# A change to a kernel

A Trainium2 kernel in raw Bass. Each change is traced through the code before it is run; then its result is given, and at the end why.

## The inputs

From the reference program:

~~~python
D_MODEL = 1024
BATCH = 1
SEQ = 512
DEPTH = 1
N_META = 16
CHUNK = 64
META_PAD = (-N_META) % CHUNK
DN_HEADS = 8
DN_DK = 128
DN_DV = 128
DN_QK = DN_HEADS * DN_DK
DN_VW = DN_HEADS * DN_DV
DN_CONV = 5
SC_WIDTH = 1024
SC_CONV = 3
D_FF = -(-8 * D_MODEL // (3 * 256)) * 256
RMS_EPS = 1e-6
L2_EPS = 1e-6
SPLIT_SIZES = [DN_QK, DN_QK, DN_VW, DN_VW, 2 * DN_HEADS, 2 * DN_HEADS,
               SC_WIDTH, SC_WIDTH, SC_WIDTH, D_MODEL, D_MODEL]
W_IN_COLS = sum(SPLIT_SIZES)
SPLIT_POINTS = list(np.cumsum(SPLIT_SIZES)[:-1].tolist())
DEPTH_2 = 2
EPS_RMS = 1e-6
EPS_LN = 1e-5
W_CONV = D_MODEL
CONV_K = 31
W_POOL = D_MODEL
POOL_WINDOWS = (2, 4, 8, 16)
POOL_GROUPS = len(POOL_WINDOWS)
POOL_GW = W_POOL // POOL_GROUPS
W_EVEN_IN = 3 * W_CONV + 2 * W_POOL
W_EVEN_MIX = W_CONV + W_POOL
LRU_HEADS = 12
LRU_HD = 128
W_LRU = LRU_HEADS * LRU_HD
LRU_CONV_K = 4
LRU_C = 8.0
N_EVEN = (DEPTH_2 + 1) // 2
N_ODD = DEPTH_2 // 2
_drawn_inputs = setup_inputs
def setup_inputs(seed=0):
    out = dict(first_inputs(seed))
    for name, value in second_inputs(seed + 1).items():
        if name != "x":
            out[name + "_2"] = value
    return out
def setup_inputs(seed=0):
    import zlib
    import numpy as np
    out = dict(_drawn_inputs(seed))
    spreads = {}
    factors = {'dn_norm_w': 7.421,
     'norm2_w': 3.879,
     'norm_even_2': 4.611,
     'conv_a_b_2': 8.0,
     'ln_a_g_2': 8.0,
     'ln_a_b_2': 33.067,
     'pool_b_2': 8.0,
     'norm_odd_2': 6.127,
     'b_rg_2': 64.0,
     'b_ig_2': 47.006,
     'final_norm_2': 7.984,
     'conv_c_b_2': 8.0}
    for name, (base, spread) in spreads.items():
        noise = np.random.default_rng([zlib.crc32(name.encode()), seed]).standard_normal(out[name].shape)
        drawn = base * np.exp(spread * noise) if base else spread * noise
        out[name] = __import__('jax').numpy.asarray(drawn.astype(out[name].dtype))
    for name, factor in factors.items():
        out[name] = (out[name] * factor).astype(out[name].dtype)
    return out
~~~

## The kernel

This version passes the check below. Parts that the changes do not touch are left out, as marked.

~~~python
from contextlib import ExitStack
import numpy as np
import concourse.bass as bass
from concourse import mybir
F32 = mybir.dt.float32
F32R = mybir.dt.float32r
BF16 = mybir.dt.bfloat16
ALU = mybir.AluOpType
ACT = mybir.ActivationFunctionType
P = 128
D = 1024
KT = D // P
SEQ = 512
# ... lines 14 to 16 left out
H = 8
CH = 128
NCH = SEQ // CH
NB = NCH + 1
# ... lines 21 to 46 left out
PARAMS = [("norm1", KT, 1), ("cq", H, 5), ("ck", H, 5), ("cv", H, 5), ("sc", KT, 3), ("dnn", 1, 1),
          ("norm2", KT, 1), ("fin1", KT, 1), ("even", KT, 1), ("ca", KT, 31), ("cab", KT, 1),
          ("lng", KT, 1), ("lnb", KT, 1), ("pb", KT, 1), ("psc", KT, 1), ("odd", KT, 1), ("cc", LT, 4),
          ("ccb", LT, 1), ("brg", LT, 1), ("big", LT, 1), ("lam", LT, 1), ("fin2", KT, 1)]
PAR = {}
NPAR = 0
for _name, _n, _k in PARAMS:
    PAR[_name] = (NPAR, _n, _k)
    NPAR += _n * _k
NPAR_PAD = NPAR + (-NPAR) % 8
CONSTS = ["ident", "ones", "ones128", "mean1024", "mean128", "uf", "vf", "ub", "vb", "nf", "nb"]
# ... lines 58 to 60 left out
SIDE = {1: [("ba", 0)], 2: [("bat", 0)], 3: [("gd", 0)], 4: [("dk", 0)], 5: [("kt", 0)], 6: [("n2", 0)],
        9: [("pg", 0)], 10: [("pk", 0)], 11: [("pg", 1)], 12: [("pk", 1)], 13: [("pg", 2), ("kt", 1)], 14: [("pk", 2), ("n2", 1)],
# ... lines 63 to 66 left out
class Signal:
    def __init__(self, sem, **parts):
        self.sem, self.base, n = sem, {}, 0
        for name, count in parts.items():
            self.base[name] = n
            n += count
    def at(self, part, n):
        return self.sem, self.base[part] + n
class Mark:
    def __init__(self, sem):
        self.sem = sem
    def at(self, n):
        return self.sem, n + 1
def build(nc, a, out):
    ctx = ExitStack()
    with ctx:
        def sem(name):
            return ctx.enter_context(nc.semaphore(name))
        start = nc.sbuf_base + (-nc.sbuf_base) % 32
        top = [start]
        def at(name, shape, offset, dt=F32):
            return nc.alloc_sbuf_tensor_at(name, shape, dt, offset=offset)
# ... lines 89 to 99 left out
        par = put("par", [P, NPAR_PAD])
        cf = put("cf", [P, len(CONSTS), P])
        small = put("small", [P, 128])
# ... lines 103 to 112 left out
        k_tok = z("k_tok", [P, 2, NCH, HG, P], 50688)
        v_tok = z("v_tok", [P, 2, NCH, HG, P], 67072)
# ... lines 115 to 121 left out
        n2 = z("n2", [P, NB, H], tb + 1600)
# ... lines 123 to 129 left out
        W = 103680
# ... lines 131 to 141 left out
        ksq = z("ksq", [P, NCH * HG, P], W2 + 4224)
# ... lines 143 to 159 left out
        zero = z("zero", [P, 344], W + 10560)
# ... lines 161 to 198 left out
        ps = ctx.enter_context(nc.psum_tensor("ps", [P, 8, 512], F32))
        def cmat(name):
            return cf[:, CIDX[name], :]
        def pcol(name, tile, tap=0):
            o, n, k = PAR[name]
            return par[:, o:o + n * k].rearrange("p (n k) -> p n k", k=k)[:, tile, tap:tap + 1]
        def row(i, n=SEQ, off=0):
            return tmp[:, i, off:off + n]
        def pair(v):
            return v.rearrange("p (b n) -> p b n", b=2)
        eps_col = small[:, 124:125]
        eps128_col = small[:, 125:126]
        eps5_col = small[:, 126:127]
        lam2 = small[:, 0:12]
        lamc = small[:, 112:124]
# ... lines 214 to 223 left out
        ss = Signal(sem("s_ss"), n1=1, q=H, z=H, n2=1, n3=2, mu=1, va=1, n4=1, fin=1)
        pg = Signal(sem("s_pg"), ba=1, bat=1, dk=1)
        ev = Signal(sem("s_ev"), z=KT, sc=KT, bsc=KT, bdn=KT, gu=FT, glu=KT, bval=KT,
                    agate=KT, bgate=KT, xr=LT, lru=2 * LT, lgate=LT)
        si = Signal(sem("s_si"), t=3 * H)
        rt = Signal(sem("s_rt"), n1=1, q=H, z=H, n2=1, n3=2, va=1, n4=1, lru=1, fin=1)
        sq = Signal(sem("s_sq"), n1=KT, q=H, z=H, out=KT, down=2 * KT, va=KT, mix=KT, lout=KT)
        hi = Signal(sem("s_rnd"), n1=KT, sc=KT, bdn=KT, n2=KT, gu=FT, n3=KT, bval=KT, bgate=KT, n4=KT,
                    xr=LT, lgate=LT)
        au = Signal(sem("s_au"), u=KT)
        ahi = Signal(sem("s_ahi"), a=KT)
# ... lines 235 to 242 stand in the diff
        ln = Signal(sem("s_ln"), su=KT, mu=1, c=KT, n=KT, a=KT)
# ... lines 244 to 250 stand in the diff
        zhi, zlo = Signal(sem("s_zhi"), z=KT), Signal(sem("s_zlo"), z=KT)
        alo = Signal(sem("s_alo"), a=KT)
        nr = Signal(sem("s_nr"), q=H)
        pz = Signal(sem("s_pz"), st=1, oT=1)
        m_gr, m_kk, m_qk, m_kt, m_ktm, m_vt, m_vtm = (Mark(sem(f"m_{n}")) for n in ("gr", "kk", "qk", "kt", "ktm", "vt", "vtm"))
        m_arg, m_a, m_p, m_kte, m_vte, m_vme, m_nc, m_sub = (Mark(sem(f"m_{n}")) for n in ("arg", "a", "p", "kte", "vte", "vme", "nc", "sub"))
# ... lines 257 to 295 left out
        def cell(tab, n, c, h0, count, width):
            return tab[0:n, c, h0:h0 + count].unsqueeze(2).to_broadcast([n, count, width])
# ... lines 298 to 308 left out
        def dve_bat(e):
            e.wait_ge(*pg.at("bat", 1))
            e.wait_ge(*hh.at("n1", KT))
# ... lines 312 to 314 left out
            dt = small[:, 16:32].unsqueeze(1).to_broadcast([P, NB, 16])
            e.tensor_copy(beta[:], ba[:, :, 0:16]).then_inc(dg.sem, 1)
            e.tensor_tensor(t0, ba[:, :, 16:32], dt, ALU.add).then_inc(dg.sem, 1)
            e.wait_ge(*dg.at("ch", 1))
            e.tensor_scalar(t[1], t[0], -1.0, None, ALU.mult).then_inc(dg.sem, 1)
            e.wait_ge(*dg.at("ch", 2))
            e.tensor_tensor(t[1], t[1], t[0], ALU.min).then_inc(dg.sem, 1)
        def dve_gd(e):
            t = [tmpc[:, i, :] for i in range(4)]
            t0 = t[0].rearrange("p (c n) -> p c n", c=NB)
            ea = small[:, 32:48].unsqueeze(1).to_broadcast([P, NB, 16])
            e.wait_ge(*ga.at("ex", 1))
            n = log1p(e, dg, "ch", 3, t[1], t[2], t[3])
            e.scalar_tensor_tensor(t[0], t[0], 0.0, t[1], ALU.max, ALU.add).then_inc(dg.sem, 1)
            e.wait_ge(*dg.at("ch", n + 1))
            e.wait_ge(*ga.at("eA", 1))
            e.scalar_tensor_tensor(gdec[:], t0, -1.0, ea, ALU.mult, ALU.mult).then_inc(dg.sem, 1)
            for _ in range(20 - n - 2):
                e.sem_inc(dg.sem, 1)
        def pe_pg(e, x):
            hf, h0, c = pair_of(x)
            for d in range(2):
# ... lines 337 to 342 left out
                for u in range(HG):
                    g = gdec[:, c, d * H + h0 + u:d * H + h0 + u + 1].to_broadcast([P, P])
                    mm = e.matmul(bankv(6 + d, P, P)[:, u], g, cmat("ub" if d else "uf"), start=True, stop=True)
# ... lines 346 to 359 left out
        def dve_pg(e, x):
            hf, h0, c = pair_of(x)
            for d in range(2):
                m = 2 * x + d
                e.wait_ge(*m_gr.at(m))
                if m < 2:
                    e.wait_ge(*lo.at("n1", KT))
                spilled(e, s_pP, m)
                for u in range(HG):
                    v = e.scalar_tensor_tensor(dec[:, d, u], bankv(6 + d, P, P)[:, u], gcol[:, c, d * H + h0 + u:d * H + h0 + u + 1],
                                               cmat("nb" if d else "nf"), ALU.subtract, ALU.add)
                v.then_inc(m_arg.sem, 1)
        def act_pg(e, x):
            for d in range(2):
                m = 2 * x + d
                e.wait_ge(*m_arg.at(m))
                if x == 0:
                    e.wait_ge(*lo.at("n1", KT))
# ... lines 378 to 430 left out
        def sub_part(e, hf, part):
# ... lines 432 to 445 left out
            for j in range(first, last):
# ... lines 447 to 449 left out
                e.tensor_tensor(prd, blk[:, j + 1:, j:j + 1].to_broadcast([P, k, w]), inv[:, j:j + 1, 0:w].to_broadcast([P, k, w]),
# ... lines 451 to 464 left out
        def pe_kt(e, hf):
            for i in range(HG):
# ... lines 467 to 470 left out
                elif hf:
                    e.wait_ge(*rt.at("q", HG))
                for c in range(NCH):
                    mm = e.transpose(ps[:, 4 + i % 2, c * P:(c + 1) * P], kT[:, h, toks(c + 1)], cmat("ident"))
                mm.then_inc(m_kt.sem, 1)
            e.wait_ge(*m_kte.at(HG * hf + 2))
            for i in range(HG):
                mm = e.transpose(ps[0:META, 4, i * P:(i + 1) * P], kT[:, HG * hf + i, 0:META], cmat("ident"))
            mm.then_inc(m_ktm.sem, 1)
        def dve_kt(e, hf):
            for i in range(HG):
                e.wait_ge(*m_kt.at(HG * hf + i))
                e.tensor_copy(k_tok[:, hf, :, i, :], ps[:, 4 + i % 2, :].rearrange("p (c n) -> p c n", c=NCH)).then_inc(m_kte.sem, 1)
        def act_kt(e, hf):
            e.wait_ge(*m_ktm.at(hf))
            e.wait_ge(*hh.at("n1", KT))
# ... lines 487 to 494 left out
        def dve_n2(e, hf):
            h = slice(HG * hf, HG * hf + HG)
            e.wait_ge(*m_ksq.at(2 * hf + 1))
            e.wait_ge(*dg.at("n2", 1))
            e.tensor_reduce(n2[:, 1:NB, h], ksq[:].rearrange("p (c u) m -> p c u m", u=HG), mybir.AxisListType.X, ALU.add).then_inc(m_nc.sem, 1)
            e.tensor_reduce(n2[0:META, 0, h], ksq_m[0:META], mybir.AxisListType.X, ALU.add).then_inc(m_nc.sem, 1)
            e.wait_ge(*m_nc.at(4 * hf + 1))
            e.tensor_scalar(n2[:, :, h], n2[:, :, h], 1e-6, None, ALU.add).then_inc(m_nc.sem, 1)
            e.wait_ge(*m_nc.at(4 * hf + 2))
            e.reciprocal(rn[:, :, h], n2[:, :, h]).then_inc(dg2.sem, 1)
# ... lines 505 to 510 left out
        def act_nk(e, hf):
            h = slice(HG * hf, HG * hf + HG)
            e.wait_ge(*m_nc.at(4 * hf + 2))
            e.activation(nk[:, :, h], n2[:, :, h], ACT.Sqrt).then_inc(m_nk.sem, 1)
        def pe_vt(e, p):
            for i in range(2):
                h = 2 * p + i
                e.wait_ge(*si.at("t", tile_of("v", h) + 1))
                if p == 0:
                    e.wait_ge(*m_mc.at(3))
                    e.wait_ge(*rt.at("q", H))
# ... lines 522 to 525 left out
                for c in range(NCH):
                    mm = e.transpose(ps[:, 4 + i, c * P:(c + 1) * P], vT[:, h, toks(c + 1)], cmat("ident"))
                mm.then_inc(m_vt.sem, 1)
            e.wait_ge(*m_vte.at(2 * p))
            for i in range(2):
                mm = e.transpose(ps[0:META, 4, i * P:(i + 1) * P], vT[:, 2 * p + i, 0:META], cmat("ident"))
            mm.then_inc(m_vtm.sem, 1)
        def dve_vt(e, p):
# ... lines 534 to 541 left out
            for i in range(2):
                h = 2 * p + i
                e.wait_ge(*m_vt.at(h))
                e.tensor_tensor(v_tok[:, h // HG, :, h % HG, :], ps[:, 4 + i, :].rearrange("p (c n) -> p c n", c=NCH),
                                nk[:, 1:NB, h:h + 1].to_broadcast([P, NCH, P]), ALU.mult).then_inc(m_vte.sem, 1)
# ... lines 547 to 549 left out
        def pe_mg(e):
            e.wait_ge(*rt.at("q", H))
            e.wait_ge(*m_kme.at(1))
            for h in range(H):
                g = gdec[0:META, 0, h:h + 1].to_broadcast([META, META])
                e.matmul(ps[0:META, 4, h * META:(h + 1) * META], g, cmat("uf")[0:META, 0:META], start=True, stop=True)
# ... lines 556 to 560 left out
        def dve_mg(e):
# ... lines 562 to 564 left out
            e.tensor_tensor(m_dec[0:META], m_dec[0:META], cmat("nf")[0:META, 0:META].unsqueeze(1).to_broadcast([META, H, META]), ALU.add).then_inc(m_mc.sem, 1)
# ... lines 566 to 578 left out
        def dve_msub(e):
# ... lines 580 to 585 left out
            for j in range(META - 1):
# ... lines 587 to 589 left out
                e.tensor_tensor(prd, blk[:, j + 1:, j:j + 1].to_broadcast([H, k, w]), inv[:, j:j + 1, 0:w].to_broadcast([H, k, w]), ALU.mult).then_inc(m_ms.sem, 1)
# ... lines 591 to 631 left out
        def blocks(t, odd):
            return t[:].rearrange("p u (n two b) -> p u two n b", two=2, b=BLK)[:, :, odd]
# ... lines 634 to 818 left out
        def act_on_sq(e, h):
            if h >= 2:
                e.wait_ge(*ss.at("z", h - 1))
# ... lines 822 to 826 left out
        def pe_on(e, h):
            e.wait_ge(*sq.at("z", h + 1))
            if h >= 2:
                e.wait_ge(*rt.at("z", h - 1))
            else:
                e.wait_ge(*ev.at("z", KT))
            e.matmul(ps[:, 6 + h % 2, :], cmat("mean128"), on_sq[h // HG][:, h % 2, :], start=True, stop=True).then_inc(ss.sem, 1)
        def act_on_rt(e, h):
            e.wait_ge(*ss.at("z", h + 1))
            if h >= 2:
                e.wait_ge(*dv.at("z", 2 * (h - 2) + 1))
            e.activation(on_r[h // HG][:, h % 2, :], ps[:, 6 + h % 2, :], ACT.Sqrt, bias=eps_col).then_inc(rt.sem, 1)
        def dve_on(e, h):
            r = on_r[h // HG][:, h % 2, :]
            e.wait_ge(*rt.at("z", h + 1))
            e.reciprocal(r, r).then_inc(rc.sem, 1)
            e.wait_ge(*rc.at("z", h + 1))
            e.scalar_tensor_tensor(oT[:, h, :], oT[:, h, :], pcol("dnn", 0), r, ALU.mult, ALU.mult).then_inc(dv.sem, 1)
# ... lines 845 to 862 left out
        def conv_step(e, k, t):
# ... lines 864 to 866 left out
            w = pcol("ca", k, TAPS - 1 - t)
            if t == 0:
                return e.tensor_scalar(acc, u_in[:, k, :], w, pcol("cab", k), ALU.mult, ALU.add)
# ... lines 870 to 878 left out
        def log1p(e, sig, part, n, y, t1, t2):
# ... lines 880 to 882 left out
            e.reciprocal(t2, t1).then_inc(sig.sem, 1)
# ... lines 884 to 902 left out
        def sp_program(e):
# ... lines 904 to 911 left out
            for n in range(len(TILES) + 1):
                if n < len(TILES):
                    load_unit(e, n + RAW)
                if n == 3:
                    e.wait_ge(*dg.at("zero", 1))
                    for t in (d_x, d_y):
                        e.dma_start(bass.AP(tensor=t, offset=0, ap=[[8256, P], [344, 24], [1, 344]]), zero[:].unsqueeze(1).to_broadcast([P, 24, 344])).then_inc(s_zf, 16)
# ... lines 919 to 943 left out
                    load_unit(e, BASE["z"] + RAW + 2 * (q - 4))
                    load_unit(e, BASE["z"] + RAW + 2 * (q - 4) + 1)
            for u in range(BASE["z"] + RAW + KT, NU):
                load_unit(e, u)
            for k in range(0, KT, 2):
# ... lines 949 to 954 stand in the diff
            e.wait_ge(s_cst, 64)
            e.wait_ge(*ad.at("n1", KT - 1))
            for b, (t0, t1) in enumerate(BOTH):
                mm = e.matmul(ps[:, 4 + b, 0:HALF], cmat("mean1024"), cacc[:, 0, t0:t1], start=True, stop=True)
            mm.then_inc(ss.sem, 1)
            for n in range(len(TILES) + 1):
                if n < len(TILES):
                    if n == 0:
                        e.wait_ge(*dg.at("halo", 4))
                    if n >= 2:
                        e.wait_ge(*cv.at("t", 4 * (n - 1)))
                    gemm(e, n, [ps[:, 2 * (n % 2) + v, 0:HALF + 4] for v in range(2)], TAP5, hp_hi, hp_lo, K8,
                         ready=(lambda k: lo.at("n1", k + 1)) if n == 0 else None).then_inc(s_pe, 1)
                i = query(n - 2)
                if i is not None:
                    e.wait_ge(*sq.at("q", i + 1))
                    if i >= 1:
                        e.wait_ge(*rt.at("q", i))
# ... lines 973 to 975 left out
                    for v in range(2):
                        mm = e.matmul(ps[:, 4 + v, 0:HALF], cmat("ones128"), sqv[:, i % 2, v * HALF:(v + 1) * HALF], start=True, stop=True)
                    mm.then_inc(ss.sem, 1)
                for task, arg in SIDE.get(n, ()):
                    if task == "ba":
                        e.wait_ge(*dg.at("wlo", 1))
# ... lines 982 to 987 left out
                    if task == "bat":
                        e.wait_ge(*ga.at("bac", 1))
                        for c in range(NB):
                            t0 = META + (c - 1) * CH if c else 0
                            mm = e.transpose(ps[:, 6, 32 * c:32 * c + 32], ba_f[:, t0:t0 + P], cmat("ident")[0:32, 0:32])
                        mm.then_inc(pg.sem, 1)
                    if task == "dk":
                        e.wait_ge(*dg.at("ch", 20))
                        for i, mats in enumerate((("uf", "ub"), ("vf", "vb"), ("ones", "ones"))):
                            for d in range(2):
                                e.matmul(decays()[:, i, 1:NB, d * H:(d + 1) * H], cmat(mats[d]), gdec[:, 1:NB, d * H:(d + 1) * H], start=True, stop=True)
                            mm = e.matmul(decays()[:, i, 0, :], cmat(mats[0])[0:META, :], gdec[0:META, 0, :], start=True, stop=True)
# ... lines 1000 to 1066 left out
                gemm(e, BASE["bdn"] + 2 * j + 1, [ps[:, 2 * (j % 2) + 1, :]], ALL, od_hi, od_lo, K8,
                     ready=(lambda k: zlo.at("z", k + 1)) if j == 0 else None).then_inc(s_pe, 1)
            e.wait_ge(*dv.at("bdn", 2 * 7 + 1))
            for j in range(KT):
                if j >= 4:
                    e.wait_ge(*dv.at("out", j - 3))
# ... lines 1073 to 1079 stand in the diff
                    e.wait_ge(*ev.at("gu", j - 1))
                gemm(e, BASE["gu"] + 2 * j, [ps[:, 2 * (j % 2), :]], TOK, h_hi, h_lo, K8,
                     ready=(lambda k: lo.at("n2", k + 1)) if j == 0 else None).then_inc(s_pe, 1)
                if j >= 2:
                    e.wait_ge(*dv.at("gu", j - 1))
                gemm(e, BASE["gu"] + 2 * j + 1, [ps[:, 2 * (j % 2) + 1, :]], TOK, h_hi, h_lo, K8).then_inc(s_pe, 1)
            e.wait_ge(*dv.at("gu", FT))
            for j in range(KT):
                if j >= 4:
                    e.wait_ge(*dv.at("down", j - 3))
                for p, (k0, n) in enumerate(((0, 8), (8, 8), (16, 6))):
# ... lines 1091 to 1098 stand in the diff
                    e.wait_ge(*dv.at("glu", j - 1))
                gemm(e, BASE["glu"] + 2 * j, [ps[:, 2 * (j % 2), :]], TOK, h_hi, h_lo, K8,
                     ready=(lambda k: lo.at("n3", k + 1)) if j == 0 else None).then_inc(s_pe, 1)
                if j >= 2:
                    e.wait_ge(*ev.at("glu", j - 1))
                gemm(e, BASE["glu"] + 2 * j + 1, [ps[:, 2 * (j % 2) + 1, :]], TOK, h_hi, h_lo, K8).then_inc(s_pe, 1)
# ... lines 1105 to 1122 left out
            for j in range(KT):
                e.wait_ge(*(ev.at("bgate", j - 3) if j >= 4 else ev.at("agate", j + 5)))
                gemm(e, BASE["bgate"] + j, [ps[:, j % 4, :]], TOK, h_hi, h_lo, K8).then_inc(s_pe, 1)
                if j == 1:
                    e.wait_ge(*ln.at("su", KT))
                    e.matmul(ps[:, 4, :], cmat("mean1024"), row(6), start=True, stop=True).then_inc(ss.sem, 1)
                if j == 2:
                    e.wait_ge(*ad.at("va", KT))
                    e.matmul(ps[:, 5, :], cmat("mean1024"), row(7), start=True, stop=True).then_inc(ss.sem, 1)
            e.wait_ge(*ev.at("bgate", KT))
            for j in range(KT):
                if j >= 4:
                    e.wait_ge(*dv.at("mix", j - 3))
                gemm(e, BASE["mix"] + 2 * j, [ps[:, j % 4, :]], ALL, mx_hi, mx_lo, K8, True, False,
                     ready=(lambda k: alo.at("a", k + 1)) if j == 0 else None).then_inc(s_pe, 1)
# ... lines 1138 to 1144 stand in the diff
                    e.wait_ge(*ev.at("xr", j - 3))
# ... lines 1146 to 1152 stand in the diff
                for q in range(3):
                    for g in range(2):
                        mm = gemm(e, BASE["lru"] + j, [ps[:, 2 * q + g, :]], ALL, xc_hi, xc_lo, [(2 * q + g, 3 * j + q)],
                                  ready=lambda k: lo.at("xr", k + 1))
                mm.then_inc(s_pe, 1)
            for j in range(LT):
                e.wait_ge(*(ev.at("lgate", j - 3) if j >= 4 else ev.at("lru", 2 * LT)))
                gemm(e, BASE["lgate"] + j, [ps[:, j % 4, :]], TOK, h_hi, h_lo, K8).then_inc(s_pe, 1)
            e.wait_ge(*ev.at("lgate", LT))
            for j in range(KT):
                if j >= 4:
                    e.wait_ge(*dv.at("lout", j - 3))
                gemm(e, BASE["lout"] + 2 * j, [ps[:, j % 4, :]], ALL, xc_hi, xc_lo, K8, True, False,
                     ready=(lambda k: lo.at("lgate", k + 1)) if j == 0 else None).then_inc(s_pe, 1)
# ... lines 1167 to 1173 stand in the diff
            for k in range(KT):
                e.wait_ge(s_x[k // 2], 16)
                if k > 2:
                    e.wait_ge(*ad.at("n1", k - 2))
                e.activation(cacc[:, 0, :] if k == 0 else sqv[:, k % 2, :], x_in[:, k, :], ACT.Square).then_inc(sq.sem, 1)
            round_unit(e, 0)
# ... lines 1180 to 1182 left out
            e.wait_ge(*ss.at("n1", 1))
            e.activation(pair(rrow[:]), ps[:, 4:6, 0:HALF], ACT.Sqrt, bias=eps_col).then_inc(rt.sem, 1)
            for k in range(KT):
                e.wait_ge(*hh.at("n1", k + 1))
                e.activation(h_hi[:, k, :], hf0[:, k % 2, :], ACT.Copy).then_inc(hi.sem, 1)
            for n in range(len(TILES) + 2):
                if n < len(TILES):
# ... lines 1190 to 1195 left out
                    e.activation(pair(cacc[:, n % 2, :]), ps[:, b:b + 2, 0:HALF], ACT.Copy, scale=pcol(QKV[what][0], h)).then_inc(m_tap.sem, 1)
# ... lines 1197 to 1201 left out
                if i is not None:
                    e.wait_ge(*si.at("t", n))
                    e.wait_ge(*ad.at("n1", KT - 1))
                    if i >= 2:
                        e.wait_ge(*ss.at("q", i - 1))
                    e.activation(sqv[:, i % 2, :], qT[:, h, :], ACT.Square).then_inc(sq.sem, 1)
                i = query(n - 2)
                if i is not None:
                    e.wait_ge(*ss.at("q", i + 1))
                    if i >= 2:
                        e.wait_ge(*nr.at("q", i - 1))
                    e.activation(pair(rbuf[:, i % 2, :]), ps[:, 4:6, 0:HALF], ACT.Sqrt, bias=eps128_col).then_inc(rt.sem, 1)
                for task, arg in SIDE.get(n, ()):
# ... lines 1215 to 1217 left out
                    if task == "bat":
                        e.wait_ge(*dg.at("b", 1))
                        e.activation(beta[:], beta[:], ACT.Sigmoid).then_inc(ga.sem, 1)
                        e.activation(small[:, 32:48], small[:, 0:16], ACT.Exp).then_inc(ga.sem, 1)
                        e.wait_ge(*dg.at("ch", 3))
# ... lines 1223 to 1229 left out
                    if task == "n2":
# ... lines 1231 to 1313 left out
            e.wait_ge(*lo.at("bdn", KT))
            for j in range(KT):
                round_unit(e, BASE["out"] + j + 2)
                e.wait_ge(*dv.at("out", j + 1))
                if j >= 3:
# ... lines 1319 to 1325 stand in the diff
            for j in range(FT + 1):
                if j < FT:
                    round_unit(e, BASE["gu"] + 2 * j + 2)
                    e.wait_ge(s_pe, BASE["gu"] + 2 * j + 1)
                    if j >= 2:
# ... lines 1331 to 1337 left out
            e.wait_ge(*dg.at("lam", 3))
            e.activation(row(1, LT), row(1, LT), ACT.Exp).then_inc(ga.sem, 1)
            for j in range(KT):
                for p in range(3):
                    round_unit(e, BASE["down"] + 3 * j + p + 2)
                e.wait_ge(*dv.at("down", j + 1))
                if j >= 3:
                    e.wait_ge(*ad.at("down", 2 * (j - 2)))
# ... lines 1346 to 1354 stand in the diff
            for j in range(KT):
                round_unit(e, BASE["glu"] + 2 * j + 2)
                round_unit(e, BASE["glu"] + 2 * j + 3)
                e.wait_ge(s_pe, BASE["glu"] + 2 * j + 2)
                if j >= 2:
# ... lines 1360 to 1375 left out
            for j in range(KT + 1):
# ... lines 1377 to 1385 left out
                if j == 1:
                    for k in range(KT):
                        e.wait_ge(*ln.at("c", k + 1))
                        if k >= 2:
                            e.wait_ge(*ad.at("va", k - 1))
                        e.activation(row(4 + k % 2), uc[:, k, :], ACT.Square).then_inc(sq.sem, 1)
                if j == 2:
                    e.wait_ge(*ss.at("va", 1))
                    e.activation(row(7), ps[:, 5, :], ACT.Sqrt, bias=eps5_col).then_inc(rt.sem, 1)
                if 3 <= j <= 6:
                    for k in (2 * j - 6, 2 * j - 5):
                        e.wait_ge(*ln.at("n", k + 1))
                        e.activation(uc[:, k, :], uc[:, k, :], ACT.Silu, bias=pcol("lnb", k), scale=pcol("lng", k)).then_inc(au.sem, 1)
# ... lines 1399 to 1404 left out
            for j in range(KT):
                round_unit(e, BASE["mix"] + 2 * j + 2)
                round_unit(e, BASE["mix"] + 2 * j + 3)
                e.wait_ge(*dv.at("mix", j + 1))
                if j >= 3:
# ... lines 1410 to 1416 stand in the diff
            e.wait_ge(*lo.at("n4", KT))
            e.wait_ge(*zr.at("xr", 2))
            for j in range(LT + 1):
                if j < LT:
                    round_unit(e, BASE["xr"] + j + 2)
# ... lines 1422 to 1428 left out
            for j in range(4):
                round_unit(e, BASE["lru"] + j + 2)
                e.wait_ge(s_pe, BASE["lru"] + j + 1)
                for q in range(3):
# ... lines 1433 to 1435 left out
                    e.activation(row(q), ps[:, 2 * q, :], ACT.Sigmoid, bias=pcol("brg", c)).then_inc(ev.sem, 1)
                    if j >= 1:
                        e.wait_ge(*dv.at("lru", 3 * (j - 1) + q + 1))
                    e.activation(row(3 + q), ps[:, 2 * q + 1, :], ACT.Sigmoid, bias=pcol("big", c)).then_inc(ev.sem, 1)
# ... lines 1440 to 1447 left out
            e.activation(rt_t[:], hs[:], ACT.Sqrt, scale=-1.0).then_inc(rt.sem, 1)
# ... lines 1449 to 1460 left out
            for j in range(KT):
                round_unit(e, BASE["lout"] + 2 * j + 2)
                round_unit(e, BASE["lout"] + 2 * j + 3)
                e.wait_ge(*dv.at("lout", j + 1))
                if j >= 3:
# ... lines 1466 to 1472 stand in the diff
                e.memset(t[:, :, T1 + 2:T1 + 4].bitcast(F32), 0.0).then_inc(dg.sem, 1)
            e.memset(n2[:], 1.0).then_inc(dg.sem, 1)
            e.memset(zero[:], 0.0).then_inc(dg.sem, 1)
            for k in range(1, KT):
                e.wait_ge(*sq.at("n1", k + 1))
                if k > 1:
                    e.wait_ge(*ad.at("n1", k - 1))
# ... lines 1480 to 1483 left out
            e.wait_ge(*rt.at("n1", 1))
            e.reciprocal(rrow[:], rrow[:]).then_inc(rc.sem, 1)
            e.wait_ge(*rc.at("n1", 1))
            for k in range(KT):
                if k > 1:
                    e.wait_ge(*lo.at("n1", k - 1))
                e.scalar_tensor_tensor(hf0[:, k % 2, :], x_in[:, k, :], pcol("norm1", k), rrow[:], ALU.mult, ALU.mult).then_inc(hh.sem, 1)
            e.wait_ge(*ga.at("wba", 1))
            e.tensor_tensor(wba_lo[:], wba[:], wba_hi[:].bitcast(F32), ALU.subtract).then_inc(dg.sem, 1)
            for n in range(len(TILES) + 1):
                i = query(n - 3)
                if i is not None:
                    e.wait_ge(*rt.at("q", i + 1))
                    e.reciprocal(rbuf[:, i % 2, :], rbuf[:, i % 2, :]).then_inc(rc.sem, 1)
                for task, arg in SIDE.get(n, ()):
# ... lines 1499 to 1504 left out
                    if task == "n2":
# ... lines 1506 to 1522 left out
                if n < len(TILES):
# ... lines 1524 to 1526 left out
                    for t in range(1, 5):
                        if t > 1:
                            e.wait_ge(*cv.at("t", 4 * n + t - 1))
                        e.scalar_tensor_tensor(acc, ps[:, b:b + 2, t:t + HALF], pcol(QKV[what][0], h, t), acc, ALU.mult, ALU.add).then_inc(cv.sem, 1)
# ... lines 1531 to 1557 left out
            for j in range(KT):
# ... lines 1559 to 1567 left out
                e.tensor_scalar(v, row(1, SEQ, 3), pcol("sc", j), None, ALU.mult).then_inc(cv.sem, 1)
                for t in (1, 2):
                    e.wait_ge(*cv.at("sc", 5 * j + 1 + t))
                    e.scalar_tensor_tensor(v, row(1, SEQ, 3 + t), pcol("sc", j, t), v, ALU.mult, ALU.add).then_inc(cv.sem, 1)
# ... lines 1572 to 1588 left out
            for j in range(KT + 1):
                if j < KT:
                    e.wait_ge(s_pe, BASE["out"] + j + 1)
                    e.tensor_tensor(x[:, j, :], x_res[:, j, :], ps[:, j % 4, :], ALU.add).then_inc(dv.sem, 1)
                if j >= 2:
                    e.wait_ge(*sq.at("out", j))
                    if j >= 3:
# ... lines 1596 to 1607 stand in the diff
                if j >= 2:
                    e.wait_ge(*lo.at("gu", j - 1))
                e.tensor_tensor(row(2 + j % 2), row(j % 2), ps[:, 2 * (j % 2) + 1, :], ALU.mult).then_inc(dv.sem, 1)
            e.wait_ge(*lo.at("gu", FT))
            o = PAR["lam"][0]
            t = [row(r, LT) for r in range(4)]
            e.tensor_scalar(t[0], par[:, o:o + LT], -1.0, None, ALU.mult).then_inc(dg.sem, 1)
            e.wait_ge(*dg.at("lam", 1))
            e.tensor_scalar(t[1], t[0], -1.0, None, ALU.mult).then_inc(dg.sem, 1)
            e.wait_ge(*dg.at("lam", 2))
            e.tensor_tensor(t[1], t[1], t[0], ALU.min).then_inc(dg.sem, 1)
            e.wait_ge(*ga.at("lam", 1))
            n = log1p(e, dg, "lam", 3, t[1], t[2], t[3])
            e.scalar_tensor_tensor(t[0], t[0], 0.0, t[1], ALU.max, ALU.add).then_inc(dg.sem, 1)
# ... lines 1622 to 1627 stand in the diff
                    e.tensor_tensor(x[:, j, :], x[:, j, :], ps[:, j % 4, :], ALU.add).then_inc(dv.sem, 1)
                if j >= 2:
                    e.wait_ge(*sq.at("down", 2 * j))
                    if j >= 3:
# ... lines 1632 to 1655 stand in the diff
                e.wait_ge(*dv.at("glu", j // 2 + 1))
                conv_steps(e, 16 * j, 16)
            for r in range(4):
                e.memset(row(r, 16), 0.0).then_inc(zr.sem, 1)
            e.wait_ge(*zr.at("bval", 4))
            e.wait_ge(*dv.at("glu", KT))
            n = 0
            for j in range(KT):
# ... lines 1664 to 1675 left out
                cnt = small[:, 48 + 16 * (j // 2):64 + 16 * (j // 2)]
# ... lines 1677 to 1681 left out
            for j in range(4):
                e.wait_ge(s_pe, BASE["pool"] + j + 1)
                for o in range(2):
                    e.tensor_scalar(yb[:, 2 * j + o, :], ps[:, 2 * (j % 2) + o, :], pcol("pb", 2 * j + o), pcol("psc", 2 * j + o), ALU.add, ALU.mult).then_inc(dv.sem, 1)
# ... lines 1686 to 1688 left out
            for j in range(KT):
# ... lines 1690 to 1701 left out
                if j == 1:
                    e.wait_ge(*ss.at("mu", 1))
# ... lines 1704 to 1707 left out
                    for k in range(KT):
                        e.wait_ge(*sq.at("va", k + 1))
                        if k:
                            e.wait_ge(*ad.at("va", k))
# ... lines 1712 to 1714 left out
                if j == 2:
                    e.wait_ge(*rt.at("va", 1))
                    e.reciprocal(row(7), row(7)).then_inc(rc.sem, 1)
                    e.wait_ge(*rc.at("va", 1))
# ... lines 1719 to 1726 left out
            for j in range(KT + 1):
                if j < KT:
                    e.wait_ge(s_pe, BASE["mix"] + 2 * j + 2)
                    e.tensor_tensor(x[:, j, :], x[:, j, :], ps[:, j % 4, :], ALU.add).then_inc(dv.sem, 1)
                if j >= 2:
                    e.wait_ge(*sq.at("mix", j))
                    if j >= 3:
# ... lines 1734 to 1745 stand in the diff
            e.wait_ge(*zr.at("xr", 2))
            for j in range(LT):
                e.wait_ge(*ev.at("xr", j + 1))
                e.tensor_scalar(xc[:, j, :], row(j % 2), pcol("cc", j), pcol("ccb", j), ALU.mult, ALU.add).then_inc(cv.sem, 1)
                for t in range(1, 4):
                    e.wait_ge(*cv.at("xr", 4 * j + t))
                    e.scalar_tensor_tensor(xc[:, j, :], row(j % 2, SEQ, t), pcol("cc", j, t), xc[:, j, :], ALU.mult, ALU.add).then_inc(cv.sem, 1)
# ... lines 1753 to 1756 left out
            e.wait_ge(*rt.at("lru", 1))
# ... lines 1758 to 1774 left out
            for j in range(KT + 1):
                if j < KT:
                    e.wait_ge(s_pe, BASE["lout"] + 2 * j + 2)
                    e.tensor_tensor(x[:, j, :], x[:, j, :], ps[:, j % 4, :], ALU.add).then_inc(dv.sem, 1)
                if j >= 2:
                    e.wait_ge(*sq.at("lout", j))
                    if j >= 3:
# ... lines 1782 to 1791 stand in the diff
            for k in range(KT):
                e.wait_ge(*hi.at("n1", k + 1))
                e.tensor_tensor(h_lo[:, k, :], hf0[:, k % 2, :], h_hi[:, k, :].bitcast(F32), ALU.subtract).then_inc(lo.sem, 1)
            e.memset(st[:, 1], 0.0).then_inc(pz.sem, 1)
            for n in range(len(TILES) + 1):
# ... lines 1797 to 1799 left out
                if i is not None:
                    e.wait_ge(*rc.at("q", i + 1))
# ... lines 1802 to 1847 left out
            for k in range(KT):
                e.wait_ge(*hi.at("n2", k + 1))
# ... lines 1850 to 1860 left out
            for k in range(KT):
                e.wait_ge(*hi.at("n3", k + 1))
# ... lines 1863 to 1885 left out
            for k in range(KT):
                e.wait_ge(*hi.at("n4", k + 1))
# ... lines 1888 to 1918 left out
def weight_stream(i):
# ... lines 1920 to 1928 left out
    mix, odd, lo = tiles_of(f["w_out_even_2"][0]), tiles_of(f["w_in_odd_2"][0]), tiles_of(f["w_out_odd_2"][0])
    rg, ig = f["w_rg_2"][0], f["w_ig_2"][0]
    s = {
# ... lines 1932 to 1940 left out
        "xr": list(odd[:LT]), "lru": [[w[3 * g + q] for q in range(3) for w in (rg, ig)] for g in range(4)],
        "lgate": list(odd[LT:]), "lout": [lo[t, k:k + 8] for t in range(KT) for k in (0, 8)],
    }
    return units_of([u for name, n in UNITS for u in s[name]])
def params(i):
    src = {"norm1": "norm1_w", "sc": "sc_conv_w", "dnn": "dn_norm_w", "norm2": "norm2_w", "fin1": "final_norm_w",
           "even": "norm_even_2", "ca": "conv_a_w_2", "cab": "conv_a_b_2", "lng": "ln_a_g_2", "lnb": "ln_a_b_2",
           "pb": "pool_b_2", "psc": "pool_scale_2", "odd": "norm_odd_2", "cc": "conv_c_w_2", "ccb": "conv_c_b_2",
           "brg": "b_rg_2", "big": "b_ig_2", "lam": "lru_lambda_2", "fin2": "final_norm_2"}
    out = np.zeros((P, NPAR_PAD), np.float32)
    for name, n, k in PARAMS:
# ... lines 1952 to 1954 left out
        else:
            v = np.asarray(i[src[name]])
        o = PAR[name][0]
        out[:, o:o + n * k] = v.reshape(k, n, P).transpose(2, 1, 0).reshape(P, n * k)
    return out
def constants():
    r = np.arange(P)
    row, col = r[:, None], r[None, :]
    one = np.ones((P, P), np.float32)
    m = {"ident": row == col, "ones": one, "ones128": one * P, "mean1024": one / D, "mean128": one / P,
         "uf": row <= col, "vf": row > col, "ub": row >= col, "vb": row < col}
    m["nf"], m["nb"] = NEG * (row > col), NEG * (row < col)
    return np.stack([m[n].astype(np.float32) for n in CONSTS], 1)
def kernel(**inputs):
# ... lines 1969 to 1972 left out
    small = np.ones((P, 128), np.float32)
    small[:, 124:127] = [EPS, P * EPS, 1e-5]
    small[:, 0:16] = i["A_log"].reshape(1, 16)
    small[:, 16:32] = i["dt_bias"].reshape(1, 16)
    for g, w in enumerate(POOLW):
        small[:, 48 + 16 * g:64 + 16 * g] = 1.0 / np.minimum(np.arange(1, 17), w)
    wba = np.zeros((P, KT, P), np.float32)
    wba[:, :, 0:32] = i["w_in"][0][:, 4 * D:4 * D + 32].reshape(KT, P, 32).transpose(1, 0, 2)
    arrays = {
# ... lines 1982 to 1984 left out
        "par": params(i), "cf": constants(), "small": small,
# ... lines 1986 to 1993 left out
~~~

## The check

Each version is built for the chip and then run in the instruction-level simulator with its race detector on. The run must end, and the outputs must be finite and agree with the reference within bounds. A version can fail by a data race, a semaphore race, a deadlock, NaN or inf, wrong values, a read of memory that it has not written, or a refusal by the build. The simulator fills memory that was never written with NaN and refuses most reads of bytes that still belong to an earlier tile.

## Change 1, to the kernel above

~~~diff
--- before.py
+++ after.py
@@ -235,8 +235,9 @@
         ga = Signal(sem("s_ga"), wba=1, bac=1, sig=1, eA=1, ex=1, dk=3, lam=1)
         te = Signal(sem("s_te"), te=2 * LT)
         ad = Signal(sem("s_ad"), n1=KT - 1, out=KT - 1, down=2 * KT - 2, va=KT, mix=KT - 1, lout=KT - 1)
-        rc = Signal(sem("s_rc"), n1=1, q=H, z=H, n2=1, n3=4, va=1, n4=1, fin=1)
+        rc = Signal(sem("s_rc"), n1=1, q=H, z=H, n2=1, n3=5, va=1, n4=1, fin=1)
         hh = Signal(sem("s_hh"), n1=KT, n2=KT, n3=KT, n4=KT, fin=KT)
+        tb_ = Signal(sem("s_spread"), n2=1, n3=2, n4=1, fin=1)
         x0 = Signal(sem("s_fin1x"), x0=KT)
         cv = Signal(sem("s_cv"), t=12 * H, sc=5 * KT, xr=4 * LT)
         cl = Signal(sem("s_cl"), c=KT * (TAPS + 1))
@@ -244,7 +245,7 @@
         dv = Signal(sem("s_dv"), z=2 * KT, bsc=KT, bdn=2 * KT, out=KT, gu=FT, down=KT, glu=KT, pool=2 * 4, bgate=KT,
                     mix=KT, lru=LT, lgate=6 * LT, lout=KT)
         dp = Signal(sem("s_dp"), p=sum(j // 2 + 4 for j in range(KT)))
-        dg = Signal(sem("s_dg"), halo=4, n2=1, zero=1, wlo=1, b=1, ch=20, lam=20)
+        dg = Signal(sem("s_dg"), halo=4, n2=1, zero=1, wlo=1, b=1, ch=20, lam=20, g2=1)
         zr = Signal(sem("s_zr"), sc=1, bval=4, xr=2)
         lo = Signal(sem("s_rem"), n1=KT, sc=KT, bdn=KT, n2=KT, gu=FT, n3=KT, bval=KT, bgate=KT, n4=KT,
                     xr=LT, lgate=LT)
@@ -949,6 +950,14 @@
                 e.wait_ge(*hh.at("fin", k + 2))
                 e.dma_start(out[:, k:k + 2, :], x[:, k:k + 2, :]).then_inc(s_out, 16)
             e.wait_ge(s_out, 16 * KT // 2)
+        def pe_cols(e, src, col):
+            for c in range(NCH):
+                mm = e.matmul(ps[:, 4, col + c:col + c + 1], src[:, c * P:(c + 1) * P], cmat("mean1024")[:, 0:1], start=True, stop=True)
+            return mm
+        def pe_spread(e, bank, col):
+            for c in range(NCH):
+                mm = e.matmul(ps[:, bank, c * P:(c + 1) * P], small[:, col + c:col + c + 1].to_broadcast([P, P]), cmat("ident"), start=True, stop=True)
+            return mm
         def pe_program(e):
             for q in range(XP):
                 e.wait_ge(s_x[q], 16)
@@ -1073,7 +1082,9 @@
                 gemm(e, BASE["out"] + j, [ps[:, j % 4, :]], ALL, me_hi, me_lo, K8,
                      ready=(lambda k: lo.at("bdn", k + 1)) if j == 0 else None).then_inc(s_pe, 1)
             e.wait_ge(*ad.at("out", KT - 1))
-            e.matmul(ps[:, 4, :], cmat("mean1024"), row(4), start=True, stop=True).then_inc(ss.sem, 1)
+            pe_cols(e, row(4), 0).then_inc(ss.sem, 1)
+            e.wait_ge(*rc.at("n2", 1))
+            pe_spread(e, 5, 16).then_inc(tb_.sem, 1)
             e.wait_ge(*dv.at("out", KT))
             for j in range(FT):
                 if j >= 2:
@@ -1091,8 +1102,11 @@
                     gemm(e, BASE["down"] + 3 * j + p, [ps[:, j % 4, :]], ALL, y_hi, y_lo, [(t, k0 + t) for t in range(n)], p == 0, p == 2,
                          ready=(lambda k: lo.at("gu", k + 1)) if j == 0 else None).then_inc(s_pe, 1)
             e.wait_ge(*ad.at("down", 2 * KT - 2))
-            e.matmul(ps[:, 4, :], cmat("mean1024"), row(7), start=True, stop=True).then_inc(ss.sem, 1)
-            e.matmul(ps[:, 5, :], cmat("mean1024"), row(4), start=True, stop=True).then_inc(ss.sem, 1)
+            pe_cols(e, row(7), 0).then_inc(ss.sem, 1)
+            pe_cols(e, row(4), 4).then_inc(ss.sem, 1)
+            e.wait_ge(*rc.at("n3", 5))
+            pe_spread(e, 5, 32).then_inc(tb_.sem, 1)
+            pe_spread(e, 6, 16).then_inc(tb_.sem, 1)
             e.wait_ge(*dv.at("down", KT))
             for j in range(KT):
                 if j >= 2:
@@ -1138,7 +1152,9 @@
                 gemm(e, BASE["mix"] + 2 * j + 1, [ps[:, j % 4, :]], ALL, mx_hi, mx_lo, [(t, KT + t) for t in range(KT)], False, True,
                      ready=(lambda k: lo.at("bgate", k - KT + 1)) if j == 0 else None).then_inc(s_pe, 1)
             e.wait_ge(*ad.at("mix", KT - 1))
-            e.matmul(ps[:, 4, :], cmat("mean1024"), row(4), start=True, stop=True).then_inc(ss.sem, 1)
+            pe_cols(e, row(4), 0).then_inc(ss.sem, 1)
+            e.wait_ge(*rc.at("n4", 1))
+            pe_spread(e, 5, 16).then_inc(tb_.sem, 1)
             e.wait_ge(*dv.at("mix", KT))
             for j in range(LT):
                 if j >= 4:
@@ -1146,7 +1162,7 @@
                 gemm(e, BASE["xr"] + j, [ps[:, j % 4, :]], TOK, h_hi, h_lo, K8,
                      ready=(lambda k: lo.at("n4", k + 1)) if j == 0 else None).then_inc(s_pe, 1)
             e.wait_ge(*ev.at("xr", LT))
-            e.wait_ge(*rt.at("n4", 1))
+            e.wait_ge(*hh.at("n4", KT))
             for j in range(4):
                 if j >= 1:
                     e.wait_ge(*ev.at("lru", 6 * j))
@@ -1167,7 +1183,9 @@
                 gemm(e, BASE["lout"] + 2 * j + 1, [ps[:, j % 4, :]], ALL, xc_hi, xc_lo, [(t, KT + t) for t in range(4)], False, True,
                      ready=(lambda k: lo.at("lgate", k + 1)) if j == 0 else None).then_inc(s_pe, 1)
             e.wait_ge(*ad.at("lout", KT - 1))
-            e.matmul(ps[:, 4, :], cmat("mean1024"), row(4), start=True, stop=True).then_inc(ss.sem, 1)
+            pe_cols(e, row(4), 0).then_inc(ss.sem, 1)
+            e.wait_ge(*rc.at("fin", 1))
+            pe_spread(e, 5, 16).then_inc(tb_.sem, 1)
         def act_program(e):
             e.dma_start(small[:], a["small"]).then_inc(s_cst, 16)
             e.dma_start(par[:], a["par"]).then_inc(s_cst, 16)
@@ -1319,7 +1337,7 @@
                     e.wait_ge(*ad.at("out", j - 2))
                 e.activation(row(4) if j == 0 else row(2 + j % 2), x[:, j, :], ACT.Square).then_inc(sq.sem, 1)
             e.wait_ge(*ss.at("n2", 1))
-            e.activation(row(3), ps[:, 4, :], ACT.Sqrt, bias=eps_col).then_inc(rt.sem, 1)
+            e.activation(small[:, 16:20], ps[:, 4, 0:4], ACT.Sqrt, bias=eps_col).then_inc(rt.sem, 1)
             for k in range(KT):
                 e.wait_ge(*hh.at("n2", k + 1))
                 e.activation(h_hi[:, k, META:T1], row(k % 2), ACT.Copy).then_inc(hi.sem, 1)
@@ -1346,9 +1364,9 @@
                 e.activation(row(4) if j == 0 else row(2 + j % 2), x[:, j, :], ACT.Square).then_inc(sq.sem, 1)
                 e.activation(row(7) if j == 0 else row(5 + j % 2), x[:, j, :], ACT.Square, scale=pcol("fin1", j)).then_inc(sq.sem, 1)
             e.wait_ge(*ss.at("n3", 2))
-            e.activation(row(5), ps[:, 5, :], ACT.Sqrt, bias=eps_col).then_inc(rt.sem, 1)
+            e.activation(small[:, 16:20], ps[:, 4, 4:8], ACT.Sqrt, bias=eps_col).then_inc(rt.sem, 1)
             e.wait_ge(*rc.at("n3", 3))
-            e.activation(row(3), row(7), ACT.Sqrt, bias=eps_col).then_inc(rt.sem, 1)
+            e.activation(small[:, 28:32], small[:, 24:28], ACT.Sqrt, bias=eps_col).then_inc(rt.sem, 1)
             for k in range(KT):
                 e.wait_ge(*hh.at("n3", k + 1))
                 e.activation(h_hi[:, k, META:T1], row(k % 2), ACT.Copy).then_inc(hi.sem, 1)
@@ -1410,7 +1428,7 @@
                     e.wait_ge(*ad.at("mix", j - 2))
                 e.activation(row(4) if j == 0 else row(2 + j % 2), x[:, j, :], ACT.Square).then_inc(sq.sem, 1)
             e.wait_ge(*ss.at("n4", 1))
-            e.activation(row(3), ps[:, 4, :], ACT.Sqrt, bias=eps_col).then_inc(rt.sem, 1)
+            e.activation(small[:, 16:20], ps[:, 4, 0:4], ACT.Sqrt, bias=eps_col).then_inc(rt.sem, 1)
             for k in range(KT):
                 e.wait_ge(*hh.at("n4", k + 1))
                 e.activation(h_hi[:, k, META:T1], row(k % 2), ACT.Copy).then_inc(hi.sem, 1)
@@ -1466,7 +1484,7 @@
                     e.wait_ge(*ad.at("lout", j - 2))
                 e.activation(row(4) if j == 0 else row(2 + j % 2), x[:, j, :], ACT.Square).then_inc(sq.sem, 1)
             e.wait_ge(*ss.at("fin", 1))
-            e.activation(row(3), ps[:, 4, :], ACT.Sqrt, bias=eps_col).then_inc(rt.sem, 1)
+            e.activation(small[:, 16:20], ps[:, 4, 0:4], ACT.Sqrt, bias=eps_col).then_inc(rt.sem, 1)
         def dve_program(e):
             for t in (hp_hi, hp_lo):
                 e.memset(t[:, :, 0:2].bitcast(F32), 0.0).then_inc(dg.sem, 1)
@@ -1596,12 +1614,12 @@
                         e.wait_ge(*ad.at("out", j - 2))
                     e.tensor_tensor(row(4), row(4), row(2 + (j - 1) % 2), ALU.add).then_inc(ad.sem, 1)
             e.wait_ge(*rt.at("n2", 1))
-            e.reciprocal(row(3), row(3)).then_inc(rc.sem, 1)
-            e.wait_ge(*rc.at("n2", 1))
+            e.reciprocal(small[:, 16:20], small[:, 16:20]).then_inc(rc.sem, 1)
+            e.wait_ge(*tb_.at("n2", 1))
             for k in range(KT):
                 if k > 1:
                     e.wait_ge(*lo.at("n2", k - 1))
-                e.scalar_tensor_tensor(row(k % 2), x[:, k, :], pcol("norm2", k), row(3), ALU.mult, ALU.mult).then_inc(hh.sem, 1)
+                e.scalar_tensor_tensor(row(k % 2), x[:, k, :], pcol("norm2", k), ps[:, 5, :], ALU.mult, ALU.mult).then_inc(hh.sem, 1)
             for j in range(FT):
                 e.wait_ge(*ev.at("gu", j + 1))
                 e.wait_ge(s_pe, BASE["gu"] + 2 * j + 2)
@@ -1622,6 +1640,8 @@
             e.wait_ge(*dg.at("lam", n + 1))
             e.tensor_scalar(lamc, t[0], -4.0, None, ALU.mult)
             e.tensor_scalar(lam2, t[0], -8.0, None, ALU.mult).then_inc(dg.sem, 1)
+            o, o2 = PAR["fin1"][0], PAR["even"][0]
+            e.tensor_tensor(small[:, 36:44], par[:, o:o + KT], par[:, o2:o2 + KT], ALU.mult).then_inc(dg.sem, 1)
             for j in range(KT + 1):
                 if j < KT:
                     e.wait_ge(s_pe, BASE["down"] + 3 * j + 3)
@@ -1632,24 +1652,28 @@
                         e.wait_ge(*ad.at("down", 2 * (j - 2)))
                     e.tensor_tensor(row(4), row(4), row(2 + (j - 1) % 2), ALU.add).then_inc(ad.sem, 1)
                     e.tensor_tensor(row(7), row(7), row(5 + (j - 1) % 2), ALU.add).then_inc(ad.sem, 1)
+            c = [small[:, 16 + 4 * i:20 + 4 * i] for i in range(5)]
             e.wait_ge(*rt.at("n3", 1))
-            e.reciprocal(row(5), row(5)).then_inc(rc.sem, 1)
+            e.reciprocal(c[0], c[0]).then_inc(rc.sem, 1)
             e.wait_ge(*rc.at("n3", 1))
-            e.tensor_tensor(row(6), row(5), row(5), ALU.mult).then_inc(rc.sem, 1)
+            e.tensor_tensor(c[1], c[0], c[0], ALU.mult).then_inc(rc.sem, 1)
             e.wait_ge(*rc.at("n3", 2))
-            e.tensor_tensor(row(7), row(6), ps[:, 4, :], ALU.mult).then_inc(rc.sem, 1)
-            for k in range(2):
-                e.scalar_tensor_tensor(x[:, k, :], x[:, k, :], pcol("fin1", k), row(5), ALU.mult, ALU.mult).then_inc(x0.sem, 1)
+            e.tensor_tensor(c[2], c[1], ps[:, 4, 0:4], ALU.mult).then_inc(rc.sem, 1)
             e.wait_ge(*rt.at("n3", 2))
-            e.reciprocal(row(3), row(3)).then_inc(rc.sem, 1)
+            e.reciprocal(c[3], c[3]).then_inc(rc.sem, 1)
             e.wait_ge(*rc.at("n3", 4))
+            e.tensor_tensor(c[4], c[3], c[0], ALU.mult).then_inc(rc.sem, 1)
+            e.wait_ge(*dg.at("g2", 1))
+            e.wait_ge(*tb_.at("n3", 1))
             for k in range(KT):
                 if k > 1:
                     e.wait_ge(*lo.at("n3", k - 1))
-                e.wait_ge(*x0.at("x0", k + 1))
-                e.scalar_tensor_tensor(row(k % 2), x[:, k, :], pcol("even", k), row(3), ALU.mult, ALU.mult).then_inc(hh.sem, 1)
-                if k + 2 < KT:
-                    e.scalar_tensor_tensor(x[:, k + 2, :], x[:, k + 2, :], pcol("fin1", k + 2), row(5), ALU.mult, ALU.mult).then_inc(x0.sem, 1)
+                e.scalar_tensor_tensor(row(k % 2), x[:, k, :], small[:, 36 + k:37 + k], ps[:, 5, :], ALU.mult, ALU.mult).then_inc(hh.sem, 1)
+            e.wait_ge(*tb_.at("n3", 2))
+            e.wait_ge(*hh.at("n3", KT))
+            for k in range(KT):
+                e.scalar_tensor_tensor(x[:, k, :], x[:, k, :], pcol("fin1", k), ps[:, 6, :], ALU.mult, ALU.mult).then_inc(x0.sem, 1)
+            e.wait_ge(*x0.at("x0", KT))
             for j in range(KT):
                 e.wait_ge(*ev.at("glu", j + 1))
                 e.tensor_tensor(u_in[:, j, :], row(j % 2), ps[:, 2 * (j % 2), :], ALU.mult).then_inc(dv.sem, 1)
@@ -1734,12 +1758,12 @@
                         e.wait_ge(*ad.at("mix", j - 2))
                     e.tensor_tensor(row(4), row(4), row(2 + (j - 1) % 2), ALU.add).then_inc(ad.sem, 1)
             e.wait_ge(*rt.at("n4", 1))
-            e.reciprocal(row(3), row(3)).then_inc(rc.sem, 1)
-            e.wait_ge(*rc.at("n4", 1))
+            e.reciprocal(small[:, 16:20], small[:, 16:20]).then_inc(rc.sem, 1)
+            e.wait_ge(*tb_.at("n4", 1))
             for k in range(KT):
                 if k > 1:
                     e.wait_ge(*lo.at("n4", k - 1))
-                e.scalar_tensor_tensor(row(k % 2), x[:, k, :], pcol("odd", k), row(3), ALU.mult, ALU.mult).then_inc(hh.sem, 1)
+                e.scalar_tensor_tensor(row(k % 2), x[:, k, :], pcol("odd", k), ps[:, 5, :], ALU.mult, ALU.mult).then_inc(hh.sem, 1)
             e.wait_ge(*lo.at("n4", KT))
             for r in range(2):
                 e.memset(row(r, 3), 0.0).then_inc(zr.sem, 1)
@@ -1782,10 +1806,10 @@
                         e.wait_ge(*ad.at("lout", j - 2))
                     e.tensor_tensor(row(4), row(4), row(2 + (j - 1) % 2), ALU.add).then_inc(ad.sem, 1)
             e.wait_ge(*rt.at("fin", 1))
-            e.reciprocal(row(3), row(3)).then_inc(rc.sem, 1)
-            e.wait_ge(*rc.at("fin", 1))
+            e.reciprocal(small[:, 16:20], small[:, 16:20]).then_inc(rc.sem, 1)
+            e.wait_ge(*tb_.at("fin", 1))
             for k in range(KT):
-                e.scalar_tensor_tensor(x[:, k, :], x[:, k, :], pcol("fin2", k), row(3), ALU.mult, ALU.mult).then_inc(hh.sem, 1)
+                e.scalar_tensor_tensor(x[:, k, :], x[:, k, :], pcol("fin2", k), ps[:, 5, :], ALU.mult, ALU.mult).then_inc(hh.sem, 1)
         def pool_program(e):
             split_unit(e, 0)
             split_unit(e, 1)
~~~

### Trace

1. The hunks, in order.
- Signals: `rc` n3 goes from 4 to 5. A new semaphore `tb_` has n2=1, n3=2, n4=1, fin=1. `dg` gains `g2=1` after `lam=20`.
- New helpers: `pe_cols` writes bank 4 in four one-column matmuls. `pe_spread` writes a full bank from four columns of `small`.
- PE at n2, n3, n4 and fin: columns go to bank 4, spreads to bank 5, and at n3 also to bank 6. Before `lru`, the wait moves from `rt` n4 to `hh` n4.
- ACT: square roots now write `small[:, 16:20]`, and `small[:, 28:32]` at n3.
- DVE: reciprocals act on columns of `small`, and the scaling reads bank 5 or 6. A product goes to `small[:, 36:44]` with one increment of `dg`. The fused n3 scaling waits for `dg` g2, and the x0 loop is moved.

2. Arithmetic of `pe_cols`. With c=0 the stationary operand is `src[:, 0:128]` and the moving one is `mean1024[:, 0:1]`. The output [128, 1] is each token's sum over partitions divided by 1024. c=3 handles tokens 384 to 511. At n2 this gives columns 0 to 3. Could four starts in one bank spoil each other? A start clears written-bits and not data (the Trainium skill, PSUM), and none of these columns is accumulated later, so columns 0 to 2 survive c=3.

3. Arithmetic of `pe_spread`. The stationary operand is one column broadcast to [128, 128] and the moving one is `ident`. Hence out[m, n] = r[n], with n the token inside chunk c. For c=0 columns 0:128 are filled, and for c=3 columns 384:512. This is the row that `row(3)` held before. The broadcast stationary form also occurs in `pe_pg` with `gdec`. Both operands are in SBUF and the bank holds 512 fp32 values. Legal and correct.

4. Algebra at n3. `pe_cols(e, row(7), 0)` gives the mean of fin1²x² in 0:4; `row(4)` gives the mean of x² in 4:8. ACT takes the root of 4:8 into 16:20.
- c[0] = r1, c[1] = r1², c[2] = r1² times columns 0:4.
- ACT writes c[3] = 28:32 from 24:28; its reciprocal is r2.
- c[4] = 32:36 = r1·r2.

Spread from 32 to bank 5 gives r1·r2; spread from 16 to bank 6 gives r1. The first scaling uses fin1·even·r1·r2, the second fin1·r1. Both agree with the old two-step result.

5. Counts on `rc` at n3: reciprocal c[0] is 1, square 2, product 3, reciprocal c[3] 4, product c[4] 5. ACT waits for 3, DVE for 1, 2 and 4, PE for 5. No count is missing, so the bases of n4 and fin hold. `tb_` gets 1, 2, 1, 1, which matches its parts.

6. Columns of `small`. `dt_bias` at 16:32 is read by `dve_bat`, and 32:48 by `dve_gd`, both before `dk`; ACT writes 16:20 only after ss n2. Do later tenants collide? `lam2` is 0:12, `lamc` 112:124, the pool counts 48:112, the epsilons 124:127. 36:44 clears 32:36 and 48. At n3 ACT overwrites 16:20 after PE's n2 spread: it waits for ss n3, issued on PE behind that spread, and PE matmuls complete in order. The n4 and fin rewrites are guarded by their `ss` waits in the same way.

7. Banks. At n2, DVE reads bank 5 while PE runs `gu` on banks 0 to 3; PE next writes bank 5 after rc n3, far along DVE's queue. At n3, DVE reads bank 5 while PE may fill bank 6, a different bank; DVE waits for tb_ n3 2 before reading it. ACT's read of bank 4 ends before DVE's, through rt n3 1. At n4, `lru` writes `2 * q + g`, banks 0 to 5, so bank 5 is at risk from the scaling reads; `e.wait_ge(*hh.at("n4", KT))` closes that. It also implies that ACT's bank 4 read is done, since DVE waited for rt n4 first. At fin nothing follows on PE.

8. WAR on `x` at n3. The fused loop reads x[k], and the second loop rewrites it after hh n3 8. `e.wait_ge(*x0.at("x0", KT))` then covers the rewrites. The scaled rows 0 and 1 keep their `lo` waits at k>1.

9. The semaphore `dg`. Bases: halo 0, n2 4, zero 5, wlo 6, b 7, ch 8, lam 28, g2 48. So `dg.at("g2", 1)` is 49. How many increments arrive? `ch` is padded: in `dve_gd`, `for _ in range(20 - n - 2)` calls `e.sem_inc`, so lam begins at exactly 28.
The lam block: negation 1, second negation 2, minimum 3, then `n = log1p(e, dg, "lam", 3, ...)` ends at n. The `scalar_tensor_tensor` gives n+1, `lamc` has no increment, `lam2` gives n+2. The next printed lines are the new product (n+3) and then the `down` loop. There is no padding here. Before the change lam was the last part, so a short count harmed nothing.

10. Does n+2 reach 20? The body of `log1p` is mostly left out, so n is not printed. The same function with the same start 3 serves `ch`, where the count must be filled up by `20 - n - 2` increments so that PE can wait for `ch` 20. That padding has a purpose only if n is below 18, and 20 looks like a round upper bound. If n is 16, for example, the last value is 28+19 = 47, while the wait asks for 49. All other printed `dg` increments come earlier on the same engine, and no other printed line adds to it after the product.

11. Following it on. DVE reaches `e.wait_ge(*dg.at("g2", 1))` after issuing c[4]. PE has rc n3 5, does both spreads and then waits in `glu` for `lo` n3. ACT waits for hh n3 1, and pool for hi n3. DVE alone could raise `hh` or `dg`, and it is parked. Every engine stays stopped.

12. Weighing. Arithmetic, columns of `small` and banks all hold, with the n4 bank 5 read closed by the `hh` wait. The one place that does not close is the `g2` part placed behind an unpadded `lam=20`. Unless `log1p` ends at exactly 18, the wait is not met by the intended increment, and with a smaller n it is never met. The forecast is a hang at the n3 scaling.

Verdict before the run: it deadlocks (chance of passing: 17 in 100).

### Result

The version deadlocked.

~~~text
DeadlockException: Deadlock detected!
simulate(): machine quiescent with 60 timeline(s) still parked — deadlock:
  core 0 I-13693: parked on SemWait { wait: SyncWait { sync_type: semaphore, id: 137, ant_name: Some("s_rem"), wait_mode: sem_ge_imm, wait_value: Some(55), wait_reg: None }, receive_overhead_ns: 29 }
  core 0 I-13715: 
~~~

## Trying a fix

Steps 9 to 11 found this. The cut message shows `s_rem` at 55: 54 before n3, plus 1, so `lo` n3 1, which needs the scaling parked at g2. The product is increment n+3 of `lam`. A repair can wait for that count; no padding is needed.

~~~diff
--- before.py
+++ after.py
@@ -246,5 +246,5 @@
                     mix=KT, lru=LT, lgate=6 * LT, lout=KT)
         dp = Signal(sem("s_dp"), p=sum(j // 2 + 4 for j in range(KT)))
-        dg = Signal(sem("s_dg"), halo=4, n2=1, zero=1, wlo=1, b=1, ch=20, lam=20, g2=1)
+        dg = Signal(sem("s_dg"), halo=4, n2=1, zero=1, wlo=1, b=1, ch=20, lam=20)
         zr = Signal(sem("s_zr"), sc=1, bval=4, xr=2)
         lo = Signal(sem("s_rem"), n1=KT, sc=KT, bdn=KT, n2=KT, gu=FT, n3=KT, bval=KT, bgate=KT, n4=KT,
@@ -1664,5 +1664,5 @@
             e.wait_ge(*rc.at("n3", 4))
             e.tensor_tensor(c[4], c[3], c[0], ALU.mult).then_inc(rc.sem, 1)
-            e.wait_ge(*dg.at("g2", 1))
+            e.wait_ge(*dg.at("lam", n + 3))
             e.wait_ge(*tb_.at("n3", 1))
             for k in range(KT):
~~~

`dg.at("lam", n + 1)` already names the sum before `lamc`; `lam2` adds one and the product one, so `n + 3` is met exactly and still covers the write of `small[:, 36:44]`. The printed `down` loop leaves `n` alone. The remaining risk is a fault behind the hang, in the n3 spreads, the moved x0 loop or the later norms. Their counts and banks hold in the printed lines, so a pass is likely. Chance of passing: 84 in 100.

The patched version passed the check.

The pass confirms that the wait for g2's unreachable count caused the hang, and that the n3 spreads, the moved x0 loop and the later norms hold in the simulator; the patched version was not run on a chip. The patch cures the fault: `n + 3` is the product's own increment, so the order is kept and nothing is given up. Neither hunk was tested alone; dropping `g2=1` only removes an unused part.

## Why change 1 failed

The rule comes from `Signal` in the code: a part's base is the sum of the counts declared before it, whatever number of increments the earlier parts really make. A wait on a later part therefore stands for that part's own increments only if every part in front has made exactly its declared number: with too few the wait can be late or never met, and with too many it can pass early. `ch` does so through its `20 - n - 2` padding. `lam=20` did not need to, because it was the last part of `dg` and its printed waits count from its own base. A chip would hang too (not run), since no instruction supplies the missing increments.

The trace in hindsight. The forecast was right, by the real cause. Steps 9 and 10 decided it: base 48, wait 49, and a lam block without the padding that `ch` has. Recounted, the example 28+19 = 47 and the condition n = 18 in step 12 hold. Step 10 rested on the left-out body of `log1p` and inferred n below 18 from the padding; the runs bear out that the count falls short, but do not give n. Step 11 foresaw PE stopped in `glu` on `lo` n3, which fits 55. The patched version keeps the new columns, spreads and moved `hh` wait, which supports steps 2 to 8 for the simulator only.

To carry over. When a part is appended behind another on a cumulative semaphore, check that every part in front makes exactly its declared number of increments; a rounded-up count is harmless only while nothing is based after it and nothing waits for more than is really made.
